# A change to a kernel

A Trainium2 kernel in raw Bass. Each change is traced through the code before it is run; then its result is given, and at the end why.

## The inputs

From the reference program:

~~~python
D_MODEL = 1024
BATCH = 1
SEQ = 512
DEPTH = 2
N_MEM = 256
NORM_EPS = 1e-6
NEG_INF = -1e30
ATTN_BLOCK = 128
LRU_WIDTH = 1024
LRU_BLOCKS = 16
LRU_BLOCK_DIM = LRU_WIDTH // LRU_BLOCKS
CONV_WIDTH = 4
LRU_C = 8.0
LRU_A_MIN = 0.9
LRU_A_MAX = 0.999
DIL_GROUPS = ((128, 1), (512, 4), (2048, 16))
DIL_HEADS = 4
DIL_HEAD_DIM = 128
DIL_WIDTH = DIL_HEADS * DIL_HEAD_DIM
DIL_QKV = len(DIL_GROUPS) * DIL_WIDTH
MEM_HEADS = 4
MEM_HEAD_DIM = 64
MEM_WIDTH = MEM_HEADS * MEM_HEAD_DIM
NSA_HEADS = 16
NSA_KV_GROUPS = 2
NSA_HEADS_PER_GROUP = NSA_HEADS // NSA_KV_GROUPS
NSA_HEAD_DIM = 64
NSA_WIDTH = NSA_HEADS * NSA_HEAD_DIM
NSA_KV = NSA_KV_GROUPS * NSA_HEAD_DIM
CMP_BLOCK = 32
CMP_STRIDE = 16
SLC_BLOCK = 64
SLC_TOP_N = 8
WIN_SIZE = 512
PHI_HIDDEN = 256
SEL_FORCE = 1e6
N_EVEN = (DEPTH + 1) // 2
N_ODD = DEPTH // 2
HAWK_IN_SPLITS = (LRU_WIDTH, LRU_WIDTH, DIL_QKV, DIL_QKV, DIL_QKV, DIL_WIDTH, MEM_WIDTH, MEM_WIDTH)
HAWK_IN = sum(HAWK_IN_SPLITS)
MEM_LEN = 256
def setup_inputs(seed=0):
    out = dict(first_inputs(seed))
    for name, value in second_inputs(seed + 1).items():
        if name != "x":
            out[name + "_2"] = value
    return out
def setup_inputs(seed=0):
    import zlib
    import numpy as np
    out = dict(_drawn_inputs(seed))
    spreads = {}
    factors = {'hawk_norm': 5.693,
     'hawk_gate_a_b': 8.0,
     'hawk_gate_x_b': 8.0,
     'hawk_mem_norm': 8.0,
     'nsa_norm': 7.273,
     'nsa_pe_k': 8.0,
     'nsa_pe_v': 2.949,
     'nsa_mem_norm': 8.0,
     'mem_2': 3.609,
     'lambda_q1_2': 4.649,
     'lambda_k1_2': 4.924,
     'lambda_q2_2': 8.0,
     'lambda_k2_2': 6.804,
     'diff_subln_g_2': 38.924,
     'w_mem_kv_2': 3.529,
     'w_br_mem_2': 3.528,
     'router_bias_2': 6.895}
    for name, (base, spread) in spreads.items():
        noise = np.random.default_rng([zlib.crc32(name.encode()), seed]).standard_normal(out[name].shape)
        drawn = base * np.exp(spread * noise) if base else spread * noise
        out[name] = __import__('jax').numpy.asarray(drawn.astype(out[name].dtype))
    for name, factor in factors.items():
        out[name] = (out[name] * factor).astype(out[name].dtype)
    return out
~~~

## The kernel

This version passes the check below. Parts that the changes do not touch are left out, as marked.

~~~python
import itertools
from collections import namedtuple
from contextlib import ExitStack, contextmanager
import concourse.bass as bass
import numpy as np
from concourse import mybir
F32 = mybir.dt.float32
F32R = mybir.dt.float32r
I32 = mybir.dt.int32
ALU = mybir.AluOpType
ACT = mybir.ActivationFunctionType
AX_X = mybir.AxisListType.X
P = 128
BANK = 512
SEQ = 512
TT = SEQ // P
D = 1024
DK = D // P
N_MEM = 256
MT = N_MEM // P
BIG = 1e30
LRU = 1024
CONV_W = 4
HAWK_COLS = dict(xa=0, za=1024, q=2048, k=3584, v=5120, zb=6656, qm=7168, zm=7424)
DIL_GROUPS, DIL_HEADS, DIL_HD = 3, 4, 128
MEM_HEADS, MEM_HD = 4, 64
# ... lines 27 to 29 left out
NSA_HEADS, NSA_GROUPS, NSA_HD = 16, 2, 64
# ... lines 31 to 33 left out
NSA_OUT = 1280
# ... lines 35 to 38 left out
N_EXPERTS, N_EGROUPS, PER_GROUP, D_FF = 16, 4, 4, 512
# ... lines 40 to 46 left out
def bag(**values):
    return namedtuple("Names", list(values))(**values)
class Chip:
    ps = ident = columns = w_slots = rotate = col = fetched = n_fetched = None
@contextmanager
def stage(nc, *names):
    sems, every, number = {}, [], next(stages)
    for name in names:
        base, _, n = name.partition("*")
# ... lines 56 to 58 left out
    with nc.Block() as block:
        yield block, bag(**sems)
# ... lines 61 to 64 left out
def Tensors(nc):
    with ExitStack() as stack:
        def make(name, shape, dtype=F32):
            t = stack.enter_context(nc.sbuf_tensor(f"{name}_{next(tensors_made)}", shape, dtype))
            places[t.name] = (nc, nc.sbuf_base - 4 * int(np.prod(shape[1:])))
            return t
        yield make
def flat(ap):
    return ap.rearrange("p a b -> p (a b)")
def one(t, index, parts=slice(0, P)):
    return t[parts, bass.ds(index, 1), :].rearrange("p a b -> p (a b)")
def pairs(eng, n, first=0):
# ... lines 77 to 92 left out
    return bag(hi=sb(f"{name}_hi", [P, k, n]), lo=sb(f"{name}_lo", [P, k, n]))
# ... lines 94 to 97 left out
def split(dve, hi, lo, rounded, at, done):
    dve.tensor_copy(as_r(hi), lo).then_inc(rounded, 1)
    dve.wait_ge(rounded, at)
    dve.tensor_tensor(as_r(lo), lo, as_r(hi).bitcast(F32), ALU.subtract).then_inc(done, 1)
def weight_part(m, slot):
    w = m.w_slots[slot]
    return w[:, 0:4, :], w[:, 4:8, :]
def rows_of(w, k0, ks, col, n):
    return w[k0 * P:(k0 + ks) * P, col:col + n].rearrange("(k p) n -> p k n", p=P)
def fetch_ahead(nc, m, pieces):
    with stage(nc) as (block, s):
        @block.sync
        def _(sp):
            for slot, src in enumerate(pieces):
                sp.dma_start(weight_part(m, slot)[1][:, 0:src.shape[1], 0:src.shape[2]], src).then_inc(m.fetched, 16)
    m.n_fetched += len(pieces)
def take_fetched(sp, m, loaded):
    sp.wait_ge(m.fetched, 16 * m.n_fetched)
# ... lines 116 to 127 stand in the diff
        low = job.get("low")
        return low is not None and (job["kind"] != "M" or low[j] is not None)
# ... lines 130 to 142 stand in the diff
        job = plan[n].job
        x, (hi, lo) = job.get("x", xT), weight_part(m, slot)
        bank = (4 * (n % 2) + j) * BANK
        kind, col, w, first_col, toks_of = job["kind"], j * P, job["width"], 0, [j]
        if kind == "M":
            kind, col, w = job["parts"][j]
            first_col, toks_of = col, range(TT)
        for at, t in enumerate(toks_of if kind == "N" else [0]):
            for k in range(4):
                row = 4 * slot + k
                if kind == "T":
                    ntok = job.get("ntok", SEQ)
                    cols = slice(col, col + P)
                    mm = three_passes(pe, ps[:, bank:bank + ntok], (hi[:, k, cols], lo[:, k, cols]),
                                      (x.hi[:, row, 0:ntok], x.lo[:, row, 0:ntok]), row == 0, row == DK - 1)
                else:
                    toks, cols = slice(t * P, (t + 1) * P), slice(first_col, first_col + w)
                    mm = three_passes(pe, ps[:, bank + at * w:bank + (at + 1) * w], (x.hi[:, row, toks], x.lo[:, row, toks]),
                                      (hi[:, k, cols], lo[:, k, cols]), row == 0 and at == 0,
# ... lines 162 to 193 stand in the diff
                for j in range(per):
                    work = angles.turned[:, (turn + j) % 2, :]
                    dve.wait_ge(s.rotated, turn + j + 1)
                    if turn + j >= 2:
                        dve.wait_ge(s.lo_taken, turn + j - 1)
                    dve.tensor_tensor(work, bank_of(n, j), angles.sin[:, :], ALU.mult).then_inc(s.crossed, 1)
                    dve.wait_ge(s.crossed, turn + j + 1)
                    dve.wait_ge(s.straight, turn + j + 1)
                    dve.tensor_tensor(work, raw[:, 4 * c + j, :], work, ALU.add).then_inc(s.summed, 1)
                    if j:
                        low_of_turned(raw, hi, scale, c, j - 1, turn)
                low_of_turned(raw, hi, scale, c, per - 1, turn)
            def low_of_turned(raw, hi, scale, c, j, turn):
                dve.wait_ge(s.hi_taken, turn + j + 1)
# ... lines 208 to 225 stand in the diff
                if n:
                    take_turned(n - 1)
# ... lines 228 to 243 stand in the diff
                        before = plan[n - 1]
                        for i in range(before.per):
                            pe.wait_ge(s.tile_taken, before.tile + i + 1)
# ... lines 247 to 278 stand in the diff
    return lambda act, bank, c, j: act.activation(
        dst[:, j, c * width:(c + 1) * width], bank, func)
def memory_kv(memT, w_kv, n_cols, KT, V):
    return [
        dict(w=w_kv, col=0, chunks=1, width=n_cols, kind="T", take=take_T(KT), x=memT, ntok=N_MEM),
        dict(w=w_kv, col=n_cols, chunks=1, width=n_cols, kind="N", take=take_N(V, width=n_cols), x=memT, ntok=N_MEM),
    ]
def to_columns(nc, m, src, tiles, dst, gain=None, pair=None):
    n = src.shape[2] // P
    width = tiles * P
    with stage(nc, "turned", "taken", "split") as (block, s):
        @block.tensor
        def _(pe):
            for k in range(n):
                if k >= 8:
                    pe.wait_ge(s.split if pair else s.taken, k - 7)
# ... lines 295 to 299 left out
        def _(act):
            for k in range(n):
                act.wait_ge(s.turned, k + 1)
                bank = m.ps[:, (k % 8) * BANK:(k % 8) * BANK + width]
                to = as_r(pair.hi[:, k, 0:width]) if pair else dst[k][:, 0:width]
                scale = 1.0 if gain is None else gain[:, k:k + 1]
                act.activation(to, bank, ACT.Copy, scale=scale).then_inc(s.taken, 1)
        if pair:
            @block.vector
            def _(dve):
                for k in range(n):
                    dve.wait_ge(s.taken, k + 1)
                    bank = m.ps[:, (k % 8) * BANK:(k % 8) * BANK + width]
                    dve.scalar_tensor_tensor(out=as_r(pair.lo[:, k, 0:width]), in0=bank,
                                             scalar=1.0 if gain is None else gain[:, k:k + 1],
                                             in1=as_r(pair.hi[:, k, 0:width]).bitcast(F32), op0=ALU.mult, op1=ALU.subtract).then_inc(s.split, 1)
# ... lines 316 to 322 left out
def rms_rows(nc, m, src, tiles, dst, eps):
    with Tensors(nc) as sb, stage(nc, "summed", "shifted", "rooted", "inverted") as (block, s):
# ... lines 325 to 329 left out
        def _(act):
            for t in range(tiles):
                act.activation(dst[:, t, :], src[:, t, :], ACT.Square, accum_out=sums[:, t:t + 1]).then_inc(s.summed, 1)
            act.wait_ge(s.shifted, 1)
            act.activation(root[:, 0:tiles], var[:, 0:tiles], ACT.Sqrt).then_inc(s.rooted, 1)
        @block.vector
        def _(dve):
            dve.wait_ge(s.summed, tiles)
            dve.tensor_scalar(var[:, 0:tiles], sums[:, 0:tiles], 1.0 / D, eps, ALU.mult, ALU.add).then_inc(s.shifted, 1)
            dve.wait_ge(s.rooted, 1)
            dve.reciprocal(inv[:, 0:tiles], root[:, 0:tiles]).then_inc(s.inverted, 1)
# ... lines 341 to 344 left out
def layer_norm_rows(nc, m, x, gain, shift):
    with Tensors(nc) as sb, stage(nc, "row_loaded", "totalled", "averaged", "centred", "squared", "shifted",
# ... lines 347 to 359 left out
        def _(sp):
            sp.dma_start(g[:, :], gain.partition_broadcast(P)).then_inc(s.row_loaded, 16)
            sp.dma_start(b[:, :], shift.partition_broadcast(P)).then_inc(s.row_loaded, 16)
        @block.scalar
        def _(act):
# ... lines 365 to 371 left out
            act.activation(root[:, :], var[:, :], ACT.Sqrt).then_inc(s.rooted, 1)
# ... lines 373 to 398 left out
def output_product(nc, m, yT, w, x, rescale=1.0, ahead=False):
    K = len(yT)
    steps = [(n, k0, ks) for n in range(2) for k0, ks in pieces_of(K)]
    per_half = len(steps) // 2
    with Tensors(nc) as sb, stage(nc, "weights_loaded*2", "rounded", "y_split", "weights_split", "read") as (block, s):
        hi = sb("y_hi", [P, K, SEQ])
# ... lines 405 to 429 left out
        def _(dve):
            done = 0
            def add(n):
                for t in range(TT):
                    dve.wait_ge(s.read, TT * ((n + 1) * per_half - 1) + t + 1)
                    cols = x[:, t, n * 512:(n + 1) * 512]
# ... lines 436 to 453 left out
    return bag(pieces=running(len(u["pieces"]) for u in units),
               chunks=running(len(u["chunks"]) for u in units),
               dve_copies=running(sum(c["by"] == "dve" for c in u["chunks"]) for u in units),
               act_copies=running(sum(c["by"] == "act" for c in u["chunks"]) for u in units),
               products=running(u.get("products") is not None for u in units),
               closed=running(u["closes"] for u in units),
               scaled=running(len(u["pieces"]) if u["scales"] else 0 for u in units),
               mixed=running(len(u["pieces"]) if u["mixes"] else 0 for u in units))
def piece(mms, at, n, col, stat=0, parts=1, ready=None):
    return bag(mms=mms, at=at, n=n, col=col, stat=stat, parts=parts, ready=ready)
def unit(kind, pieces, chunks, closes=True, scales=True, mixes=False, **more):
    return dict(more, kind=kind, pieces=pieces, chunks=chunks, closes=closes, scales=scales, mixes=mixes)
def column_attention(nc, m, units, n_sets, lag, n_buf, n_slots, mode, tables=None, finish_by="dve", minus_lam=None,
                     zero_rows=(), zeros=None):
    ps = m.ps
# ... lines 469 to 472 left out
    width = 1280
# ... lines 474 to 476 left out
    with Tensors(nc) as sb, stage(nc, "scores_ready", "scanned", "spread_found", "exp_done", "factors_done", "weighed", "scaled",
# ... lines 478 to 480 left out
        for _ in range(n_buf + 2 - 6):
# ... lines 482 to 513 left out
        def _(sp):
            for rows in zero_rows:
                sp.dma_start(rows.rearrange("(b p) d -> p b d", p=P),
                             zeros[:, :].unsqueeze(1).broadcast_to([P, MAX_BLOCKS, D])).then_inc(s.cleared, 16)
            if zero_rows:
                sp.wait_ge(s.cleared, 16 * len(zero_rows))
# ... lines 520 to 650 left out
                        dve.tensor_copy(key_place(k, c), ps[:, c["at"]:c["at"] + c["n"]]).then_inc(s.copied_dve, 1)
# ... lines 652 to 667 left out
        def _(act):
            def exponent(k):
                u = units[k]
                slot = k % n_slots
                if u["kind"] == "plain":
                    wait_room(act, k)
                for n, p in enumerate(u["pieces"]):
# ... lines 675 to 680 left out
                    else:
                        for i in range(p.parts):
                            at = p.stat + i
                            ins = act.activation(part(p, e(k, p), i), part(p, score_ap(p), i), ACT.Exp,
                                                 bias=ntop[:, slot, at:at + 1], accum_out=total[:, slot, at:at + 1])
# ... lines 686 to 710 left out
        def _(pool):
            def build(head):
                if head >= 2:
                    pool.wait_ge(s.scanned, tables["free"](head, cnt))
                tables["build"](pool, head).then_inc(s.tabled, 1)
            def build_quad(q):
                if q >= 2:
                    pool.wait_ge(s.scanned, tables["free_quad"](q, cnt))
                quads(pool, q).then_inc(s.quad_tabled, 1)
            def scale(k):
                u = units[k]
                w = wt[:, k % n_slots, :]
                for n, p in enumerate(u["pieces"]):
                    if u["kind"] == "cmp":
                        blocks = e(k, p).rearrange("p (a n) -> p a n", n=32)
# ... lines 726 to 753 left out
def causal_chunks(base, first="dve", second="dve", third="act"):
    def turns(j):
# ... lines 756 to 768 left out
def memory_columns(nc, m, heads, hd, score_mms, value_of, finish):
    per = P // hd
    units = []
    for h in range(heads):
        base = 1024 * (h % 2)
        units.append(unit(
# ... lines 775 to 777 left out
            [dict(by="dve" if j else "act", at=2048 + j * 512, n=512, dst=j * 512,
                  turns=[(t * N_MEM + j * P, 2048 + j * 512 + t * P) for t in range(TT)]) for j in range(MT)],
# ... lines 780 to 782 left out
    column_attention(nc, m, units, 2, 2, 3, 3, "alone")
def gated_by(yT, first=0):
    return lambda dve, bank, n: dve.tensor_tensor(yT[:, first + n, :], bank, yT[:, first + n, :], ALU.mult)
def memory_jobs(qms, kms, vm, w_kv, memT, qm_job):
    qms_, kms_ = stack_halves(qms, 2, MEM_HD ** -0.5), twice_halves(kms, 2)
    return [
        dict(w=w_kv, col=0, chunks=1, width=256, kind="T", take=kms_.hi, low=kms_.low, x=memT, ntok=N_MEM),
        dict(w=w_kv, col=256, chunks=1, width=256, kind="N", x=memT, ntok=N_MEM,
             take=lambda act, bank, c, j: act.activation(
                 vm[:, j, :, :].rearrange("p a (b d) -> p a b d", d=64)[:, :, 0:3:2, :],
                 bank.rearrange("p (a b d) -> p a b d", a=2, b=2), ACT.Copy)),
        dict(qm_job, take=qms_.hi, low=qms_.low),
    ]
def memory_heads_64(nc, m, qms, kms, vm, yT, first):
# ... lines 797 to 864 stand in the diff
                    else:
# ... lines 866 to 900 stand in the diff
        lruT = sb("lru_T", [P, DK, SEQ])
        w = a["hawk_w_in"][0]
        def job(name, chunks, width, kind, take, skip=0):
            return dict(w=w, col=HAWK_COLS[name] + skip, chunks=chunks, width=width, kind=kind, take=take)
        fetch_ahead(nc, m, job_pieces(job("xa", 2, 512, "T", None)))
        with Tensors(nc) as sb1:
            rows = sb1("rows", [P, TT, D])
            rms_rows(nc, m, x, TT, rows, NORM_EPS)
            to_columns(nc, m, rows, TT, None, m.col["hawk_norm"], xT)
        restT = sb("rest_T", [P, DIL_HEADS + 2, SEQ])
        with Tensors(nc) as sb1:
            xa = sb1("xa", [P, DK, 3 + SEQ])
            qms = sb1("qm_stack", [P, MEM_HEADS, SEQ])
            kms = sb1("km_twice", [P, MEM_HEADS, 2, N_MEM])
            vm = sb1("vm", [P, MT, MEM_HEADS // 2, 192])
# ... lines 916 to 929 stand in the diff
            qT = sb1("qT", [P, 12, SEQ])
            kT = sb1("kT", [P, 12, SEQ])
            v = sb1("v", [P, TT, 1536])
            projection(nc, m, xT, [
                job("q", 3, 512, "T", take_T(qT, scale=DIL_HD ** -0.5)),
                job("k", 3, 512, "T", take_T(kT)),
                job("v", 3, 512, "N", take_N(v)),
            ], ahead=True)
            dilated(nc, m, a, qT, kT, v, restT)
        fetch_ahead(nc, m, output_pieces(a["hawk_w_out"][0]))
        yT = [lruT[:, k, :] for k in range(DK)] + [restT[:, k, :] for k in range(DIL_HEADS + 2)]
        output_product(nc, m, yT, a["hawk_w_out"][0], x, ahead=True)
COLUMN_VECTORS = [
    ("hawk_norm", DK), ("hawk_conv_w", CONV_W * DK), ("hawk_conv_b", DK), ("hawk_gate_a_b", DK), ("hawk_gate_x_b", DK),
# ... lines 944 to 946 left out
def load_columns(nc, m, a):
    with Tensors(nc) as sb, stage(nc, "zeroed", "loaded", "turned") as (block, s):
        rows = sb("vector_rows", [P, 2, P])
        places, at = [], 0
# ... lines 951 to 957 left out
        def _(dve):
            dve.memset(rows[:, :, :], 0.0).then_inc(s.zeroed, 1)
            dve.wait_ge(s.turned, 2)
            dve.tensor_copy(m.columns[:, :], m.ps[:, 0:2 * P])
        @block.sync
        def _(sp):
            sp.wait_ge(s.zeroed, 1)
# ... lines 965 to 970 left out
        def _(pe):
            pe.wait_ge(s.loaded, 16 * len(places))
            for g in range(2):
                pe.transpose(m.ps[:, g * P:(g + 1) * P], rows[:, g, :], m.ident[:, :]).then_inc(s.turned, 1)
def normed_memory(nc, m, mem, gain, memT, room=None, blank=()):
# ... lines 976 to 980 left out
            def _(sp):
                sp.dma_start(rows[:, :, :], mem.rearrange("(t p) d -> p t d", p=P)).then_inc(s.loaded, 16)
                sp.wait_ge(s.loaded, 16)
            @block.gpsimd
            def _(pool):
                for t in blank:
                    pool.memset(t[:, :, :, :], 0.0)
# ... lines 988 to 993 left out
NEAR_COL = (0, 128, 384, 640)
NEAR_ORDER = ((1, 2), (2, 2), (3, 4), (0, 4))
def near_chunks(base):
    return [dict(by="dve", at=base, n=512, dst=0,
                 turns=[(NEAR_COL[0], base), (NEAR_COL[1], base + P), (NEAR_COL[1] + P, base + 2 * P), (NEAR_COL[2], base + 3 * P)]),
            dict(by="act", at=base + 512, n=384, dst=512,
                 turns=[(NEAR_COL[2] + P, base + 512), (NEAR_COL[3], base + 512 + P), (NEAR_COL[3] + P, base + 512 + 2 * P)])]
# ... lines 1001 to 1007 left out
        at = (0, 256, 256 + SEQ, 256 + 2 * SEQ)
        with stage(nc, "loaded") as (block, s):
            @block.sync
            def _(sp):
                for g, name in enumerate(("dist_near", "dist_by4", "dist_by16")):
                    sp.dma_start(dist[:, at[g]:at[g + 1]], a[name]).then_inc(s.loaded, 16)
                sp.wait_ge(s.loaded, 48)
# ... lines 1015 to 1043 left out
def take_halves(dst, shift):
    def take(act, bank):
        for g in range(NSA_GROUPS):
            for h in range(2):
                n = SEQ - shift * h
                ins = act.activation(dst[64 * h:64 * h + 64, g, 0:n], bank[64 * g:64 * g + 64, shift * h:SEQ], ACT.Copy)
        return ins
    return take
def take_all(dst, func=ACT.Copy):
# ... lines 1053 to 1055 left out
def compress(nc, m, a, kc, vc, k_cmp, v_cmp):
    n_pos = CMP_BLOCK // 2
    n_col = SEQ // CMP_STRIDE + 1
    with Tensors(nc) as sb, stage(nc, "w1_loaded*2", "w2_loaded", "zeroed", "embedded", "offset", "hidden_ready",
# ... lines 1060 to 1065 left out
        N = NSA_GROUPS * N_CMP
# ... lines 1067 to 1120 left out
        def _(act):
            for n in range(4):
                act.wait_ge(s.offset, n + 1)
                blocks = m.ps[:, (4 + n) * BANK:(4 + n) * BANK + NSA_GROUPS * n_col].rearrange("p (g n) -> p g n", n=n_col)
                act.activation(hid[:, n, :].rearrange("p (g n) -> p g n", n=N_CMP), blocks[:, :, 0:N_CMP], ACT.Silu,
                               bias=off[:, n:n + 1]).then_inc(s.hidden, 1)
def stack_halves(dst, per, scale=1.0):
# ... lines 1128 to 1138 left out
    return bag(hi=hi, low=low)
def twice_halves(dst, per=1):
# ... lines 1141 to 1153 left out
    return bag(hi=hi, low=low)
# ... lines 1155 to 1163 left out
    def job(name, chunks, width, kind, take):
        return dict(w=w, col=NSA_COLS[name], chunks=chunks, width=width, kind=kind, take=take)
    with Tensors(nc) as sb:
        yT = sb("nsa_yT", [P, NSA_OUT // P, SEQ])
# ... lines 1168 to 1216 left out
            def _(sp):
                sp.dma_start(causal[:, :], a["dist_causal"]).then_inc(s.loaded, 16)
                sp.dma_start(cmp_tab[:, :, :], a["dist_cmp"]).then_inc(s.loaded, 16)
                sp.dma_start(sees_any[:, :], a["sees_any"]).then_inc(s.loaded, 16)
                sp.wait_ge(s.loaded, 48)
            @block.gpsimd
            def _(pool):
                pool.memset(zeros[:, :], 0.0)
            @block.vector
            def _(dve):
                dve.wait_ge(s.loaded, 48)
                g = gates[:, 0, 0:3 * NSA_HEADS:3]
                dve.tensor_scalar(g, g, sees_any[:, 0:1], None, ALU.mult)
# ... lines 1230 to 1274 left out
        turns = sb("turns", [P, SEQ])
        @block.sync
        def _(sp):
            sp.dma_start(pos[:, :], a["positions_2"].partition_broadcast(P)).then_inc(s.loaded, 16)
            sp.dma_start(freq[:, :], a["rope_freq"]).then_inc(s.loaded, 16)
# ... lines 1280 to 1305 left out
        def _(act):
            act.wait_ge(s.reduced, 1)
            act.activation(sin[:, :], sin[:, :], ACT.Sin)
            act.activation(cos[:, :], cos[:, :], ACT.Sin)
# ... lines 1310 to 1317 left out
        def _(sp):
            for i, name in enumerate(("q1", "q2", "k1", "k2")):
                sp.dma_start(v[:, i, :], a[f"lambda_{name}_2"][layer:layer + 1, :].partition_broadcast(P)).then_inc(s.loaded, 16)
# ... lines 1321 to 1331 left out
        def _(act):
            act.wait_ge(s.step, 2)
            act.activation(ex[:, :], dots[:, :], ACT.Exp).then_inc(s.exped, 1)
# ... lines 1335 to 1339 left out
            def _(sp):
                sp.dma_start(mask[:, :], a["mask_causal"]).then_inc(s.loaded, 16)
                sp.wait_ge(s.loaded, 16)
# ... lines 1343 to 1368 left out
        def _(pool):
            pool.memset(ones[:, :], 1.0)
            for h in range(0, DA_HEADS, 2):
                pool.tensor_tensor(sq[:, h, :], y[:, h, :], y[:, h, :], ALU.mult).then_inc(s.squared, 1)
# ... lines 1373 to 1414 left out
    K = CONV2 // P
# ... lines 1416 to 1435 left out
    steps = [(n, b) for n in range(2) for b in range(3)]
# ... lines 1437 to 1439 left out
        K = branches[b][2]
# ... lines 1441 to 1448 left out
        for _, _, K in branches:
# ... lines 1450 to 1524 left out
def route(nc, m, a, xT, x, moe):
    G, E = N_EGROUPS, PER_GROUP
# ... lines 1527 to 1529 left out
        bias = sb("bias", [P, N_EXPERTS])
# ... lines 1531 to 1533 left out
        gm, gsel, hit, first, second, inside = (sb(n, [P, TT, 4]) for n in (
            "group_top", "group_sel", "hit", "first", "second", "inside"))
# ... lines 1536 to 1540 left out
        slot = sb("slot", [P, TT, 2])
        cnt, nblk, end = (sb(n, [P, N_EXPERTS]) for n in ("count", "blocks", "block_end"))
        number = sb("block_number", [P, MAX_BLOCKS])
        before = sb("before", [P, P])
# ... lines 1545 to 1548 left out
        def _(sp):
            sp.dma_start(w[:, :, :], a["w_router_2"].rearrange("(k p) n -> p k n", p=P)).then_inc(s.loaded, 16)
            sp.dma_start(bias[:, :], a["router_bias_2"].rearrange("(a n) -> a n", a=1).partition_broadcast(P)).then_inc(s.loaded, 16)
            sp.dma_start(number[:, :], a["block_number"].partition_broadcast(P)).then_inc(s.loaded, 16)
            sp.dma_start(before[:, :], a["before"]).then_inc(s.loaded, 16)
# ... lines 1554 to 1571 left out
        def _(act):
            act.wait_ge(s.centred, 1)
            act.activation(flat(sc[:, :, :]), flat(lg[:, :, :]), ACT.Exp).then_inc(s.exped, 1)
# ... lines 1575 to 1791 left out
        def _(pool):
            for n in range(2 * TT):
                pool.indirect_dma_start(out=rows[:, n, :], out_offset=None, in_=moe.y_rows,
                                        in_offset=bass.IndirectOffsetOnAxis(ap=moe.slot[:, n:n + 1], axis=0)).then_inc(s.fetched[n], 16)
# ... lines 1796 to 1810 left out
    def job(name, chunks, width, kind, take):
        return dict(w=w, col=IN2[name], chunks=chunks, width=width, kind=kind, take=take)
    with Tensors(nc) as sb:
        xT = columns_pair(sb, "x_cols", DK, SEQ)
# ... lines 1815 to 1868 left out
            def _(sp):
                sp.dma_start(g[:, :], a["final_norm"].rearrange("(a n) -> a n", a=1).partition_broadcast(P)).then_inc(m.fetched, 16)
# ... lines 1871 to 1874 left out
            def _(dve):
                dve.wait_ge(m.fetched, 16 * m.n_fetched)
                for t in range(TT):
                    dve.tensor_tensor(x[:, t, :], normed[:, t, :], g[:, :], ALU.mult)
# ... lines 1879 to 1908 left out
def program(nc, a, out):
    with Tensors(nc) as sb, nc.psum_tensor("ps", [P, 8 * BANK], F32) as ps:
        m = Chip()
        m.ps, m.col = ps, {}
# ... lines 1913 to 1919 left out
            def _(sp):
                sp.dma_start(m.ident[:, :], a["ident"]).then_inc(s.loaded, 16)
                sp.dma_start(x[:, :, :], a["x"][0].rearrange("(t p) d -> p t d", p=P)).then_inc(s.loaded, 16)
                sp.wait_ge(s.loaded, 32)
# ... lines 1924 to 1934 left out
        memT = columns_pair(sb, "mem2_T", DK, N_MEM)
        with stage(nc, "loaded") as (block, s):
            @block.sync
            def _(sp):
                sp.dma_start(m.rotate[:, :], a["rotate"]).then_inc(s.loaded, 16)
                sp.wait_ge(s.loaded, 16)
# ... lines 1941 to 1946 left out
            def _(sp):
                sp.dma_start(out[0].rearrange("(t p) d -> p t d", p=P), x[:, :, :]).then_inc(s.stored, 16)
                sp.wait_ge(s.stored, 16)
# ... lines 1950 to 1962 left out
~~~

## The check

Each version is built for the chip and then run in the instruction-level simulator with its race detector on. The run must end, and the outputs must be finite and agree with the reference within bounds. A version can fail by a data race, a semaphore race, a deadlock, NaN or inf, wrong values, a read of memory that it has not written, or a refusal by the build. The simulator fills memory that was never written with NaN and refuses most reads of bytes that still belong to an earlier tile.

## Change 1, to the kernel above

~~~diff
--- before.py
+++ after.py
@@ -116,12 +116,13 @@
     sp.sem_inc(loaded, 16)
 def job_pieces(job):
     return [rows_of(job["w"], 4 * slot, 4, job["col"], job["width"]) for slot in range(2)]
-def projection(nc, m, xT, jobs, ahead=False, beside=None, angles=None):
+def projection(nc, m, xT, jobs, ahead=False, beside=None, angles=None, rider=None):
     ps = m.ps
-    Chunk = namedtuple("Chunk", "job c per tile low turn")
-    plan, tiles, lows, turns = [], 0, 0, 0
+    Chunk = namedtuple("Chunk", "job c per tile low turn wn read")
+    plan, tiles, lows, turns, weighted, read = [], 0, 0, 0, 0, 0
+    rider = rider or bag(names=(), dve={}, act={}, act_first=None, pool=None, sync=None)
     def tiles_of(job):
-        if job["kind"] == "M":
+        if job["kind"] in "MG":
             return len(job["parts"])
         return job["width"] // P if job["kind"] == "T" else job.get("ntok", SEQ) // P
     def has_low(job, j):
@@ -130,13 +131,15 @@
     for job in jobs:
         for c in range(job["chunks"]):
             per = tiles_of(job)
-            plan.append(Chunk(job, c, per, tiles, lows, turns))
+            plan.append(Chunk(job, c, per, tiles, lows, turns, weighted, read))
             tiles += per
+            if job["kind"] != "G":
+                weighted, read = weighted + 1, tiles
             turns += per if job.get("turn") else 0
             lows += sum(has_low(job, j) for j in range(per))
     def bank_of(n, j):
         job = plan[n].job
-        cols = BANK if job["kind"] == "M" else job.get("ntok", SEQ) if job["kind"] == "T" else job["width"]
+        cols = BANK if job["kind"] in "MG" else job.get("ntok", SEQ) if job["kind"] == "T" else job["width"]
         at = (4 * (n % 2) + j) * BANK
         return ps[:, at:at + cols]
     def products(pe, n, j, slot):
@@ -162,32 +165,36 @@
                                       row == DK - 1 and at == len(toks_of) - 1)
         return mm
     with stage(nc, "weights_loaded*2", "rounded", "weights_split*2", "slot_read", "tile_ready", "tile_taken",
-               "tile_split", "rotated", "straight", "crossed", "summed", "hi_taken", "lo_taken", "beside") as (block, s):
+               "tile_split", "rotated", "straight", "crossed", "summed", "hi_taken", "lo_taken", "beside", *rider.names) as (block, s):
         @block.sync
         def _(sp):
-            for n, (job, c, per, tile, low, turn) in enumerate(plan):
+            for n, (job, c, per, tile, low, turn, wn, read) in enumerate(plan):
+                if job["kind"] == "G":
+                    continue
                 w = job["width"]
                 for slot in range(2):
                     if ahead and n == 0:
                         take_fetched(sp, m, s.weights_loaded[slot])
                         continue
-                    if n and slot == 0:
-                        sp.wait_ge(s.slot_read, n)
-                    elif n:
-                        sp.wait_ge(s.tile_ready, tile)
+                    if wn and slot == 0:
+                        sp.wait_ge(s.slot_read, wn)
+                    elif wn:
+                        sp.wait_ge(s.tile_ready, read)
                     sp.dma_start(weight_part(m, slot)[1][:, :, 0:w], rows_of(job["w"], 4 * slot, 4, job["col"] + c * w, w)).then_inc(
                         s.weights_loaded[slot], 16)
+                if n == 0 and rider.sync:
+                    rider.sync(sp, s)
         @block.vector
         def _(dve):
             def take_low(n):
-                job, c, per, tile, low, turn = plan[n]
+                job, c, per, tile, low, turn, wn, read = plan[n]
                 for j in range(per):
                     if has_low(job, j):
                         dve.wait_ge(s.tile_taken, tile + j + 1)
                         low_of = job["low"][j] if job["kind"] == "M" else job["low"]
                         low_of(dve, bank_of(n, j), c, j).then_inc(s.tile_split, 1)
             def take_turned(n):
-                job, c, per, tile, low, turn = plan[n]
+                job, c, per, tile, low, turn, wn, read = plan[n]
                 if not job.get("turn"):
                     return
                 raw, hi, scale = job["turn"]
@@ -208,18 +215,21 @@
                 dve.scalar_tensor_tensor(out=as_r(raw[:, 4 * c + j, :]), in0=angles.turned[:, (turn + j) % 2, :], scalar=scale,
                                          in1=as_r(hi[:, 4 * c + j, :]).bitcast(F32), op0=ALU.mult, op1=ALU.subtract).then_inc(s.lo_taken, 1)
             work = beside[1](dve, s.beside) if beside else iter(())
-            for n, (job, c, per, tile, low, turn) in enumerate(plan):
+            for n, (job, c, per, tile, low, turn, wn, read) in enumerate(plan):
                 w = job["width"]
                 if beside and n >= beside[0]:
                     dve.wait_ge(s.tile_taken, plan[n - 1].tile)
                 for slot in range(2):
                     if slot and n:
                         take_low(n - 1)
-                    dve.wait_ge(s.weights_loaded[slot], 16 * n + 16)
-                    hi, lo = weight_part(m, slot)
-                    for k in (0, 2):
-                        split(dve, hi[:, k:k + 2, 0:w], lo[:, k:k + 2, 0:w], s.rounded,
-                              4 * n + (2 * slot + k // 2 + 1), s.weights_split[slot])
+                    if job["kind"] != "G":
+                        dve.wait_ge(s.weights_loaded[slot], 16 * wn + 16)
+                        hi, lo = weight_part(m, slot)
+                        for k in (0, 2):
+                            split(dve, hi[:, k:k + 2, 0:w], lo[:, k:k + 2, 0:w], s.rounded,
+                                  4 * wn + (2 * slot + k // 2 + 1), s.weights_split[slot])
+                    if (n, slot) in rider.dve:
+                        rider.dve[n, slot](dve, s)
                     if beside and n >= beside[0]:
                         next(work, None)
                         next(work, None)
@@ -228,16 +238,23 @@
             take_low(len(plan) - 1)
             for _ in work:
                 pass
+            if "last" in rider.dve:
+                rider.dve["last"](dve, s)
         @block.tensor
         def _(pe):
-            for n, (job, c, per, tile, low, turn) in enumerate(plan):
+            for n, (job, c, per, tile, low, turn, wn, read) in enumerate(plan):
                 if n >= 2:
                     pe.wait_ge(s.tile_taken, plan[n - 1].tile)
                     if plan[n - 1].low:
                         pe.wait_ge(s.tile_split, plan[n - 1].low)
                     if plan[n - 1].turn:
                         pe.wait_ge(s.crossed, plan[n - 1].turn)
-                pe.wait_ge(s.weights_split[0], 2 * n + 2)
+                if job["kind"] == "G":
+                    job["ready"](pe, s)
+                    for j in range(per):
+                        job["product"](pe, bank_of(n, j), j).then_inc(s.tile_ready, 1)
+                    continue
+                pe.wait_ge(s.weights_split[0], 2 * wn + 2)
                 for j in range(per):
                     mm = products(pe, n, j, 0)
                     if j == 0 and n and plan[n - 1].job.get("turn"):
@@ -247,32 +264,38 @@
                             pe.matmul(bank_of(n - 1, i), m.rotate[:, :], before.job["turn"].raw[:, 4 * before.c + i, :],
                                       start=True, stop=True).then_inc(s.rotated, 1)
                 mm.then_inc(s.slot_read, 1)
-                pe.wait_ge(s.weights_split[1], 2 * n + 2)
+                pe.wait_ge(s.weights_split[1], 2 * wn + 2)
                 for j in range(per):
                     products(pe, n, j, 1).then_inc(s.tile_ready, 1)
         @block.scalar
         def _(act):
             def take_turned(n):
-                job, c, per, tile, low, turn = plan[n]
+                job, c, per, tile, low, turn, wn, read = plan[n]
                 if job.get("turn"):
                     for j in range(per):
                         act.wait_ge(s.summed, turn + j + 1)
                         act.activation(as_r(job["turn"].hi[:, 4 * c + j, :]), angles.turned[:, (turn + j) % 2, :], ACT.Copy,
                                        scale=job["turn"].scale).then_inc(s.hi_taken, 1)
-            for n, (job, c, per, tile, low, turn) in enumerate(plan):
+            if rider.act_first:
+                rider.act_first(act, s)
+            for n, (job, c, per, tile, low, turn, wn, read) in enumerate(plan):
                 if n:
                     take_turned(n - 1)
                 for j in range(per):
                     act.wait_ge(s.tile_ready, tile + j + 1)
                     job["take"](act, bank_of(n, j), c, j).then_inc(s.tile_taken, 1)
+                if n in rider.act:
+                    rider.act[n](act, s)
         @block.gpsimd
         def _(pool):
-            for n, (job, c, per, tile, low, turn) in enumerate(plan):
+            for n, (job, c, per, tile, low, turn, wn, read) in enumerate(plan):
                 if job.get("turn"):
                     for j in range(per):
                         raw = job["turn"].raw[:, 4 * c + j, :]
                         pool.wait_ge(s.rotated, turn + j + 1)
                         pool.tensor_tensor(raw, raw, angles.cos[:, :], ALU.mult).then_inc(s.straight, 1)
+            if rider.pool:
+                rider.pool(pool, s)
 def take_T(dst, func=ACT.Copy, first=0, per=4, scale=1.0):
     return lambda act, bank, c, j: act.activation(dst[:, per * c + (first + j), :], bank, func, scale=scale)
 def take_N(dst, func=ACT.Copy, width=512):
@@ -797,68 +820,43 @@
     memory_columns(nc, m, MEM_HEADS, MEM_HD,
                    lambda out, h, t: stacked_scores(out, qms[:, h, t * P:(t + 1) * P], kms[:, h, :, :]),
                    lambda h, j: vm[:, j, h // 2, 64 * (h % 2):64 * (h % 2) + P], gated_by(yT, first))
-def lru(nc, m, a, xa, yT):
+def lru_rider(sb, m, a, xa, yT, steps):
     K = LRU // P
-    with Tensors(nc) as sb, stage(nc, "zeroed", "blocks_loaded", "padded", "conv", "gates_ready",
-                                  "rate", "soft", "s_ready", "root_ready", "step", "banks") as (block, s):
-        cw = m.col["hawk_conv_w"].rearrange("p (j k) -> p j k", k=K)
-        cb, gab, gxb, lam = (m.col[f"hawk_{n}"] for n in ("conv_b", "gate_a_b", "gate_x_b", "lambda"))
-        sp_ = sb("softplus", [P, 6, K])
-        blocks = [sb("blocks_a", [P, K, P]), sb("blocks_x", [P, K, P])]
-        xc = sb("xc", [P, K, SEQ])
-        gi = sb("gi", [P, K, SEQ])
-        r1 = sb("r1", [P, K, SEQ])
-        @block.sync
-        def _(sp):
-            sp.wait_ge(s.zeroed, 2)
-            for blk, name in zip(blocks, ("hawk_gate_a_w", "hawk_gate_x_w")):
-                for b in range(2):
-                    sp.dma_start(blk[64 * b:64 * b + 64, :, 64 * b:64 * b + 64],
-                                 a[name][0].rearrange("(k b) i j -> b i k j", b=2)[b]).then_inc(s.blocks_loaded, 16)
-        @block.gpsimd
-        def _(pool):
-            for blk in blocks:
-                pool.memset(blk[:, :, :], 0.0).then_inc(s.zeroed, 1)
-        @block.tensor
-        def _(pe):
-            pe.wait_ge(s.blocks_loaded, 64)
-            pe.wait_ge(s.conv, K * CONV_W)
-            for c in range(K):
-                for g in range(2):
-                    n = 2 * c + g
-                    if n >= 8:
-                        pe.wait_ge(s.banks, n - 7)
-                    pe.matmul(m.ps[:, (n % 8) * BANK:(n % 8 + 1) * BANK], blocks[g][:, c, :], xc[:, c, :],
-                              start=True, stop=True).then_inc(s.gates_ready, 1)
-        @block.scalar
-        def _(act):
-            act.activation(sp_[:, 0, :], lam[:, :], ACT.Abs).then_inc(s.soft, 1)
-            act.wait_ge(s.soft, 1)
-            act.activation(sp_[:, 1, :], sp_[:, 0, :], ACT.Exp, scale=-1.0).then_inc(s.soft, 1)
-            act.wait_ge(s.soft, 2)
-            act.activation(sp_[:, 2, :], sp_[:, 1, :], ACT.Ln, bias=1.0).then_inc(s.soft, 1)
-            act.activation(sp_[:, 3, :], lam[:, :], ACT.Relu, scale=-1.0).then_inc(s.soft, 1)
-            for c in range(K):
-                for g, (dst, bias) in enumerate(((r1, gab), (gi, gxb))):
-                    n = 2 * c + g
-                    act.wait_ge(s.gates_ready, n + 1)
-                    act.activation(dst[:, c, :], m.ps[:, (n % 8) * BANK:(n % 8 + 1) * BANK], ACT.Sigmoid,
-                                   bias=bias[:, c:c + 1]).then_inc(s.banks, 1)
-            act.wait_ge(s.rate, 1)
-            act.wait_ge(s.banks, 2 * K)
-            for c in range(K):
-                act.activation(r1[:, c, :], r1[:, c, :], ACT.Tanh, scale=sp_[:, 5, c:c + 1]).then_inc(s.s_ready, 1)
-            act.wait_ge(s.s_ready, K)
-            act.wait_ge(s.step, 2)
-            act.activation(xa[:, :, 0:SEQ], r1[:, :, :], ACT.Sqrt).then_inc(s.root_ready, 1)
-        @block.vector
-        def _(dve):
-            dve.memset(xa[:, :, 0:3], 0.0).then_inc(s.padded, 1)
-            dve.wait_ge(s.padded, 1)
+    cw = m.col["hawk_conv_w"].rearrange("p (j k) -> p j k", k=K)
+    cb, gab, gxb, lam = (m.col[f"hawk_{n}"] for n in ("conv_b", "gate_a_b", "gate_x_b", "lambda"))
+    soft = sb("softplus", [P, 6, K])
+    blocks = [sb("blocks_a", [P, K, P]), sb("blocks_x", [P, K, P])]
+    xc = sb("xc", [P, K, SEQ])
+    gi = sb("gi", [P, 4, SEQ])
+    rate = sb("rate", [P, 4, SEQ])
+    def sync(sp, s):
+        sp.wait_ge(s.zeroed, 2)
+        for blk, name in zip(blocks, ("hawk_gate_a_w", "hawk_gate_x_w")):
+            for b in range(2):
+                sp.dma_start(blk[64 * b:64 * b + 64, :, 64 * b:64 * b + 64],
+                             a[name][0].rearrange("(k b) i j -> b i k j", b=2)[b]).then_inc(s.blocks_loaded, 16)
+    def act_first(act, s):
+        act.activation(soft[:, 0, :], lam[:, :], ACT.Abs).then_inc(s.soft, 1)
+        act.wait_ge(s.soft, 1)
+        act.activation(soft[:, 1, :], soft[:, 0, :], ACT.Exp, scale=-1.0).then_inc(s.soft, 1)
+        act.wait_ge(s.soft, 2)
+        act.activation(soft[:, 2, :], soft[:, 1, :], ACT.Ln, bias=1.0).then_inc(s.soft, 1)
+        act.activation(soft[:, 3, :], lam[:, :], ACT.Relu, scale=-1.0).then_inc(s.soft, 1)
+    def rates(dve, s):
+        dve.memset(xa[:, :, 0:3], 0.0).then_inc(s.padded, 1)
+        dve.wait_ge(s.soft, 4)
+        dve.tensor_tensor(soft[:, 4, :], soft[:, 2, :], soft[:, 3, :], ALU.add).then_inc(s.rated, 1)
+        dve.wait_ge(s.rated, 1)
+        dve.tensor_scalar(soft[:, 5, :], soft[:, 4, :], -8.0, None, ALU.mult).then_inc(s.rated, 1)
+        dve.tensor_scalar(soft[:, 4, :], soft[:, 4, :], 4.0, None, ALU.mult).then_inc(s.rated, 1)
+        dve.wait_ge(s.padded, 1)
+    def conv(p):
+        def run(dve, s):
+            dve.wait_ge(s.tile_taken, 2 * p + 2)
             for j in range(CONV_W):
                 if j:
-                    dve.wait_ge(s.conv, K * j)
-                for c in range(K):
+                    dve.wait_ge(s.conv, 8 * p + 2 * j)
+                for c in (2 * p, 2 * p + 1):
                     x = xa[:, c, j:j + SEQ]
                     if j == 0:
                         ins = dve.tensor_scalar(xc[:, c, :], x, cw[:, 0, c:c + 1], cb[:, c:c + 1], ALU.mult, ALU.add)
@@ -866,35 +864,68 @@
                         ins = dve.scalar_tensor_tensor(out=xc[:, c, :], in0=x, scalar=cw[:, j, c:c + 1], in1=xc[:, c, :],
                                                        op0=ALU.mult, op1=ALU.add)
                     ins.then_inc(s.conv, 1)
-            dve.wait_ge(s.soft, 4)
-            dve.tensor_tensor(sp_[:, 4, :], sp_[:, 2, :], sp_[:, 3, :], ALU.add).then_inc(s.padded, 1)
-            dve.wait_ge(s.padded, 2)
-            dve.tensor_scalar(sp_[:, 5, :], sp_[:, 4, :], 4.0, None, ALU.mult).then_inc(s.rate, 1)
-            dve.wait_ge(s.banks, 2 * K)
-            dve.wait_ge(s.conv, K * CONV_W)
-            dve.tensor_tensor(flat(gi[:, :, :]), flat(gi[:, :, :]), flat(xc[:, :, :]), ALU.mult).then_inc(s.step, 1)
-            dve.wait_ge(s.step, 1)
-            dve.wait_ge(s.s_ready, K)
-            dve.tensor_scalar(flat(xc[:, :, :]), flat(r1[:, :, :]), 1.0, None, ALU.add).then_inc(s.step, 1)
-            dve.wait_ge(s.step, 2)
-            dve.reciprocal(flat(xc[:, :, :]), flat(xc[:, :, :])).then_inc(s.step, 1)
-            dve.wait_ge(s.step, 3)
-            dve.wait_ge(s.root_ready, 1)
-            dve.scalar_tensor_tensor(out=xa[:, :, 0:SEQ], in0=xa[:, :, 0:SEQ], scalar=2.0, in1=xc[:, :, :],
-                                     op0=ALU.mult, op1=ALU.mult).then_inc(s.step, 1)
-            dve.wait_ge(s.step, 4)
-            dve.memset(xa[:, :, 0:1], 1.0).then_inc(s.step, 1)
-            dve.wait_ge(s.step, 5)
-            dve.tensor_tensor(gi[:, :, :], gi[:, :, :], xa[:, :, 0:SEQ], ALU.mult).then_inc(s.step, 1)
-            dve.tensor_scalar(flat(r1[:, :, :]), flat(r1[:, :, :]), -1.0, 1.0, ALU.mult, ALU.add).then_inc(s.step, 1)
-            dve.wait_ge(s.step, 7)
-            dve.tensor_tensor(flat(r1[:, :, :]), flat(r1[:, :, :]), flat(xc[:, :, :]), ALU.mult).then_inc(s.step, 1)
-            dve.wait_ge(s.step, 8)
-            for c in range(K):
-                dve.tensor_tensor_scan(xc[:, c, :], r1[:, c, :], gi[:, c, :], 0.0, ALU.mult, ALU.add).then_inc(s.step, 1)
-            for c in range(K):
-                dve.wait_ge(s.step, 9 + c)
-                dve.tensor_tensor(yT[:, c, :], yT[:, c, :], xc[:, c, :], ALU.mult)
+        return run
+    def set_of(p):
+        return slice(2 * (p % 2), 2 * (p % 2) + 2)
+    def gate_job(p):
+        def ready(pe, s):
+            if p == 0:
+                pe.wait_ge(s.blocks_loaded, 64)
+            pe.wait_ge(s.conv, 8 * p + 8)
+        def product(pe, bank, j):
+            c = 2 * p + j // 2
+            return pe.matmul(bank, blocks[j % 2][:, c, :], xc[:, c, :], start=True, stop=True)
+        def take(act, bank, c, j):
+            c = 2 * p + j // 2
+            dst, bias = ((rate, gab), (gi, gxb))[j % 2]
+            return act.activation(dst[:, 2 * (p % 2) + j // 2, :], bank, ACT.Sigmoid, bias=bias[:, c:c + 1])
+        return dict(kind="G", chunks=1, width=BANK, parts=range(4), ready=ready, product=product, take=take)
+    def decay(p):
+        def run(act, s):
+            pair = slice(2 * p, 2 * p + 2)
+            act.wait_ge(s.tile_taken, steps.taken[p])
+            if p == 0:
+                act.wait_ge(s.rated, 3)
+            for c in (2 * p, 2 * p + 1):
+                act.activation(xa[:, c, 0:SEQ], rate[:, 2 * (p % 2) + c % 2, :], ACT.Tanh, scale=soft[:, 4, c:c + 1]).then_inc(s.tanh, 1)
+            act.wait_ge(s.tanh, 2 * p + 2)
+            for c in (2 * p, 2 * p + 1):
+                at = 2 * (p % 2) + c % 2
+                act.activation(rate[:, at, :], rate[:, at, :], ACT.Exp, scale=soft[:, 5, c:c + 1]).then_inc(s.decayed, 1)
+            act.activation(xa[:, pair, 0:SEQ], xa[:, pair, 0:SEQ], ACT.Sqrt).then_inc(s.decayed, 1)
+        return run
+    def scan(p):
+        def run(dve, s):
+            pair, at = slice(2 * p, 2 * p + 2), set_of(p)
+            dve.wait_ge(s.decayed, 3 * p + 3)
+            dve.scalar_tensor_tensor(out=xa[:, pair, 0:SEQ], in0=rate[:, at, :], scalar=1.0, in1=xa[:, pair, 0:SEQ],
+                                     op0=ALU.add, op1=ALU.mult).then_inc(s.step, 1)
+            dve.wait_ge(s.step, 3 * p + 1)
+            dve.memset(xa[:, pair, 0:1], 1.0).then_inc(s.step, 1)
+            dve.wait_ge(s.step, 3 * p + 2)
+            dve.wait_ge(s.driven, p + 1)
+            dve.tensor_tensor(gi[:, at, :], gi[:, at, :], xa[:, pair, 0:SEQ], ALU.mult).then_inc(s.step, 1)
+            dve.wait_ge(s.step, 3 * p + 3)
+            for c in (2 * p, 2 * p + 1):
+                i = 2 * (p % 2) + c % 2
+                dve.tensor_tensor_scan(xc[:, c, :], rate[:, i, :], gi[:, i, :], 0.0, ALU.mult, ALU.add).then_inc(s.scanned, 1)
+        return run
+    def pool(eng, s):
+        for blk in blocks:
+            eng.memset(blk[:, :, :], 0.0).then_inc(s.zeroed, 1)
+        for p in range(5):
+            if p:
+                eng.wait_ge(s.scanned, 2 * p)
+                pair = slice(2 * p - 2, 2 * p)
+                eng.tensor_tensor(yT[:, pair, :], yT[:, pair, :], xc[:, pair, :], ALU.mult)
+            if p < 4:
+                eng.wait_ge(s.tile_taken, steps.taken[p])
+                eng.wait_ge(s.conv, 8 * p + 8)
+                eng.tensor_tensor(gi[:, set_of(p), :], gi[:, set_of(p), :], xc[:, 2 * p:2 * p + 2, :], ALU.mult).then_inc(s.driven, 1)
+    return bag(
+        names=("zeroed", "blocks_loaded", "soft", "padded", "rated", "conv", "tanh", "decayed", "driven", "step", "scanned"),
+        dve={(0, 1): rates, **{at: conv(p) for p, at in enumerate(steps.conv)}, **{at: scan(p) for p, at in enumerate(steps.scan)}},
+        act={n: decay(p) for p, n in enumerate(steps.gates)}, act_first=act_first, pool=pool, sync=sync), gate_job
 def hawk_layer(nc, m, a, x):
     with Tensors(nc) as sb:
         xT = columns_pair(sb, "hawk_xT", DK, SEQ)
@@ -916,14 +947,17 @@
             with Tensors(nc) as sb2:
                 memT = columns_pair(sb2, "memT", DK, N_MEM)
                 normed_memory(nc, m, a["mem"][0], m.col["hawk_mem_norm"], memT, [w_[:, 0:4, :] for w_ in m.w_slots], [vm])
+                rider, gates = lru_rider(sb2, m, a, xa, lruT, bag(
+                    conv=((1, 1), (2, 0), (2, 1), (4, 0)), gates=(3, 5, 7, 10), scan=((6, 1), (8, 1), (11, 1), "last"),
+                    taken=(16, 24, 32, 40)))
+                mem_k, mem_v, mem_q = memory_jobs(qms, kms, vm, a["hawk_w_mem_kv"][0], memT, job("qm", 1, 256, "T", None))
                 projection(nc, m, xT, [
                     job("xa", 2, 512, "T", lambda act, bank, c, j: act.activation(xa[:, 4 * c + j, 3:3 + SEQ], bank, ACT.Copy)),
-                ] + memory_jobs(qms, kms, vm, a["hawk_w_mem_kv"][0], memT, job("qm", 1, 256, "T", None)) + [
-                    job("za", 2, 512, "T", take_T(lruT, ACT.Silu)),
-                    job("zb", 1, 512, "T", take_T(restT, ACT.Silu)),
+                    job("za", 1, 512, "T", take_T(lruT, ACT.Silu)), gates(0),
+                    job("za", 1, 512, "T", take_T(lruT, ACT.Silu, first=4), 512), gates(1),
+                    job("zb", 1, 512, "T", take_T(restT, ACT.Silu)), gates(2), mem_k, mem_v, gates(3), mem_q,
                     job("zm", 1, 256, "T", take_T(restT, ACT.Silu, first=4, per=2)),
-                ], ahead=True)
-            lru(nc, m, a, xa, lruT)
+                ], ahead=True, rider=rider)
             memory_heads_64(nc, m, qms, kms, vm, restT, 4)
         fetch_ahead(nc, m, job_pieces(job("q", 3, 512, "T", None)))
         with Tensors(nc) as sb1:
~~~

### Trace

1. Hunks in diff order.
   - `projection` gains `rider`; `Chunk` gains `wn` (weight chunks so far) and `read` (tiles after the last weight chunk). Kind "G" uses `parts` and one bank per tile.
   - Sync skips G, waits on `wn`/`read`, and runs `rider.sync` at n = 0.
   - Vector skips the splits for G and runs `rider.dve[n, slot]` after them, plus "last".
   - Tensor runs `ready` and `product` for G, with `2 * wn + 2` elsewhere.
   - Scalar runs `act_first` and `rider.act[n]`; gpsimd runs `rider.pool`.
   - `lru` becomes `lru_rider`: `xc` of 8 rows, `gi` and `rate` of 4 rows, eleven semaphores.
   - `hawk_layer` interleaves gates with the projections and drops the `lru` call.

2. The plan by hand, as n: tiles (wn, read).
   - 0 xa: 0-3 (0, 0). 1 xa: 4-7 (1, 4). 2 za: 8-11 (2, 8).
   - 3 gates(0): 12-15 (3, 12). 4 za: 16-19 (3, 12). 5 gates(1): 20-23 (4, 20).
   - 6 zb: 24-27 (4, 20). 7 gates(2): 28-31 (5, 28). 8 mem_k: 32-33 (5, 28).
   - 9 mem_v: 34-35 (6, 34). 10 gates(3): 36-39 (7, 36). 11 mem_q: 40-41 (7, 36). 12 zm: 42-43 (8, 42).
   - `taken=(16, 24, 32, 40)` is the end of each gate chunk, and `gates=(3, 5, 7, 10)` matches.

3. Can a weight DMA overwrite a part still in use? At n = 4 slot 0 waits `slot_read` 3, which is n = 2's first half. Slot 1 waits `tile_ready` 12, which is its second half. At n = 12 the values are 8 and 42, after n = 11. The splits wait `16 * wn + 16`, and `rounded` goes up in fours by `wn`. The counts agree.

4. PSUM. Gates(0) uses banks 4-7, last used by n = 1, and the tensor queue waits `tile_taken` 8. Gates(3) uses banks 0-3 after n = 8, waiting `tile_taken` 34 and `tile_split` 2. The low parts of n = 8 come at (9, 1), and the splits at (9, 0) and (9, 1) need nothing from n = 10, so there is no cycle. Chunk 12 waits `tile_taken` 40. Banks are safe.

5. Space. `columns_pair` gives memT 2 × 8 × 256 × 4 = 16384 bytes. The rider adds 192 + 8192 + 16384 + 8192 + 8192 = 41152, for 57536 in all. The removed `lru` held 192 + 8192 + 3 × 16384 = 57536 after memT was released. The peaks are equal.

6. Start-up. Gpsimd zeroes both blocks, sync waits `zeroed` 2 and loads 64 counts, and the gate's `ready` waits 64. `rates` zeroes `xa[:, :, 0:3]` while the Scalar engine writes columns 3 and up, so the bytes are disjoint. `soft` reaches 4 before it is read.
   `soft[:, 5]` reads `soft[:, 4]`, and the next Vector instruction rewrites `soft[:, 4]` with no wait. Is this a hazard? It is write-after-read on one queue. The Trainium skill (VectorE page) calls ACT/DVE strict FIFO in effect and measures a fault only for read-after-write; the later instruction consumes its inputs after the earlier one has. The skill does not state how the checker judges it, so a small doubt stays.

7. Convolution. `conv(0)` at (1, 1) waits `tile_taken` 2 for channels 0 and 1; `conv(3)` at (4, 0) waits 8 for channels 6 and 7. Inside, the waits are 8p + 2j, with two increments per j. At p = 3, j = 3 the wait is 30, which is exact. The gate waits 8p + 8, so `xc` is finished before the matmul.

8. Algebra. With s = tanh(4kr) and a = exp(-8kr), 1 + a = 2/(1 + s). Then (1 + a)·sqrt(s) equals the old 2·sqrt(s)/(1 + s). `soft` row 4 holds 4k and row 5 holds -8k. Position 0 is set to 1 as before. Values agree.

9. `decay(p)`: the Tanh overwrites `xa`, whose convolution reads ended before `conv` 8p + 8 and so before the gate tile. The in-place Exp waits `tanh` 2p + 2. `decayed` gains 3 per p, and `scan(p)` waits 3p + 3. Good.

10. The pool chain. `driven` p needs `tile_taken` and `conv`. `scan(p)` waits `driven` p + 1 and writes `xc` only after gpsimd and the tensor queue have read it. The final multiply waits `scanned` 2p; its yT rows come from za tiles 8-11 and 16-19, already covered by 16 and 24. Good.

11. `gi` and `rate` have only 4 rows: `set_of(p)` gives rows 0-1 for p = 0 and 2, and rows 2-3 for p = 1 and 3. Gates(2), at n = 7, write rows 0-1 again on the Scalar engine:
    `act.activation(dst[:, 2 * (p % 2) + j // 2, :], bank, ACT.Sigmoid, ...)`.
    The last readers of rows 0-1 are in `scan(0)` on the Vector engine, at (6, 1): `in0=rate[:, at, :]`, the product into `gi[:, at, :]`, and `tensor_tensor_scan(xc[:, c, :], rate[:, i, :], gi[:, i, :], ...)`. What makes the write wait for them?
    - Scalar before tile 28: only `tile_ready` 29. Its other waits are `tile_taken`, `tanh`, `soft` and `rated`; none is on `step`, `scanned` or `driven`.
    - Tensor at n = 7: `tile_taken` ≥ `plan[6].tile` = 24; `plan[6].low` is 0; `ready` waits `conv` 24, reached at (2, 1).
    - Tensor at n = 6: `weights_split[0]` ≥ 10 and `weights_split[1]` ≥ 10. The second is met by the splits at (6, 1).
    - Vector at (6, 1): the splits are issued first, and then `rider.dve[n, slot](dve, s)` runs `scan(0)`. Nothing from chunk 7 is split, because G skips it; the next split is at (8, 0), which the tensor queue awaits only after the gates of n = 7.
    So the path to the write on rows 0-1 leaves the Vector queue just before `scan(0)`. No edge runs from `scan(0)` to the write.

12. The same write against gpsimd's `gi[:, set_of(0), :]` product (`driven` 1): only `scan(0)` awaits `driven`, so that pair is unordered too.

13. Is the other reuse covered? Gates(3) at n = 10 reuse rows 2-3, read by `scan(1)` at (8, 1). The tensor queue at n = 9 waits `weights_split[0]` 14, given by splits at (9, 0) that are queued after `scan(1)` on the in-order Vector queue, and `scan(1)` itself waited `driven` 2. This pair has a weight chunk in between, which the pair of step 11 lacks.

14. Forecast. No deadlock, space or value fault appears. The fault met first is the missing order between `scan(0)` (and the gpsimd product) and the sigmoids of gates(2) into `rate` and `gi` rows 0-1. In time, chunk 6's second-half matmuls may usually hide it, but no semaphore orders it, and a race detector is expected to report a data race.

Verdict before the run: it fails with a data race (chance of passing: 12 in 100).

### Result

The version failed with a data race.

~~~text
RaceCondition: Single-core race (core 0)
WRITE(rate_34) without proper synchronization with prior op READ(rate_34) which is DVE instruction #114, but this WRITE is only synchronized with DVE instructions through #110.
Prior Instruction I-661 : DVE TensorScalarPtr wait:S[step_8_0]>=3 out=[dt.float32@xc_32_set:[[4096, 128], [1, 512]]] in=[dt.float32@rate_34_set:[[2048, 128], [1, 512]], 0, dt.float32@gi_33_set:[[2048, 128], [1, 512]]] op0=AluOpType.mult reverse0=False op1=AluOpType.add reverse1=False apply_transpose=False is_tensor_scalar_addr=False is_scalar_tensor_tensor=True is_tensor_tensor_scan=True negate_second_output=False  update:S[scanned_8_0]++1
Current Instruction I-1574 : ACT Activation wait:S[tile_ready_8_0]>=29 out=[dt.float32@rate_34_set:[[2048, 128], [1, 512]]] in=[dt.float32@ps_set+2048:[[4096, 128], [1, 512]], dt.float32@columns_1_set+52:[[256, 128], [1, 1]], 1, 0] func=ActivationFunctionType.Sigmoid  update:S[tile_taken_8_0]++1
~~~

## Trying a fix

Step 11 found this. Tile_ready>=29 is gates(2)'s first sigmoid; DVE #114 is scan(0)'s first scan, and #110 the preceding split. `ready` must wait for both scans: `scanned` 2 at p = 2. That also orders step 12's product; p = 3 gets its explicit count, 4.

~~~diff
--- before.py
+++ after.py
@@ -873,4 +873,6 @@
                 pe.wait_ge(s.blocks_loaded, 64)
             pe.wait_ge(s.conv, 8 * p + 8)
+            if p >= 2:
+                pe.wait_ge(s.scanned, 2 * p - 2)
         def product(pe, bank, j):
             c = 2 * p + j // 2
~~~

The sigmoids follow `tile_ready`, so the new tensor-queue wait puts them after both scans of `scan(p - 2)` and, through `driven`, after the gpsimd product. No cycle arises: `scan(0)` at (6, 1) and `scan(1)` at (8, 1) need only earlier gate tiles, and neither needs a split that waits for the held gates. No space is added. The remaining risk is a later fault that this race hid, perhaps among the interleaved memory jobs. Chance of passing: 87 in 100.

The patched version passed the check.

The run confirms that the `scanned` wait in `ready` closes the race and hides no second fault that the check reports; the patched version was not run on a chip. It cures the fault and keeps the change. It gives up letting gates(2)'s matmuls pass `scan(0)`; a Scalar wait before the sigmoids would avoid that. At p = 3 step 13 had already shown the order. The forecast's "need only earlier gate tiles" is false: both scans also await `decayed` and `driven`, and gpsimd raises `driven` to 2 only after `scanned` 2. None of these waits on the held gates, so there is still no cycle.

## Why change 1 failed

The rule comes from the Trainium skill's architecture page: engines synchronise only through semaphores, and unsynchronised access to the same memory is a real hazard. Before the change `gi` and `r1` had eight rows, one for each block of 128 channels, so no gate write reused a row that a scan had yet to read. A late scan on a chip could read the gate values of blocks 4 and 5 (c = 4 and 5, which the trace calls channels); this was not run.

The trace in hindsight. Step 11 decided it: the reuse of rows 0 and 1, and the `weights_split[1]` 10 edge that ends just before `scan(0)`. The `gi` product pair of step 12 was not reported, and the patched version orders it through `scanned` 2, since `scan(0)` awaits `driven` 1. The patched version keeps the write to `soft[:, 4]` right after its read, so the pass shows only that the checker does not report this pair; it does not settle how the checker judges write-after-read on one queue in general. Step 6 names the wrong page for strict FIFO: the TensorE and PSUM pages state it.

To carry over. When a change shrinks a buffer so that later stages reuse its rows, trace from each new write back to the last accesses, on every engine, of the rows it replaces. Check whether the semaphore edge leaves that queue before or after the access, especially where a chunk skips the splits that ordered its neighbours.
